# Differential attention phase: pipeline step layout reworked on all four compute engines, with the step pacing and the waits around the query/key turns renumbered to match

A Trainium2 kernel in raw Bass, reviewed for correctness before it was run.

## The reference

~~~python
import math
import jax, jax.numpy as jnp
from jax import lax
import numpy as np
D_MODEL = 1024
BATCH = 1
SEQ = 512
DEPTH = 1
RET_HEADS = 8
RET_DK = 64
RET_DV = 128
RET_CHUNK = 128
DIFF_HEADS = 8
DIFF_DK = 64
DIFF_DV = 2 * DIFF_DK
Q_BLOCK = 128
EPS = 1e-6
RET_QK = RET_HEADS * RET_DK
RET_V = RET_HEADS * RET_DV
DIFF_QK = DIFF_HEADS * 2 * DIFF_DK
DIFF_V = DIFF_HEADS * DIFF_DV
IN_SPLITS = (RET_QK, RET_QK, RET_V, RET_V, DIFF_QK, DIFF_QK, DIFF_V, DIFF_V, D_MODEL, D_MODEL)
N_IN = 2 * RET_QK + 2 * RET_V + 2 * DIFF_QK + 2 * DIFF_V + 2 * D_MODEL
def rms_norm(x, g):
    xf = x.astype(jnp.float32)
    xf = xf * lax.rsqrt(jnp.mean(xf * xf, axis=-1, keepdims=True) + EPS)
    return xf * g.astype(jnp.float32)
def retention(q, k, v):
    B, S, H, dk = q.shape
    dv = v.shape[-1]
    C = RET_CHUNK
    n = S // C
    log_gamma = jnp.log1p(-jnp.exp2(-5.0 - jnp.arange(H, dtype=jnp.float32)))
    pos = jnp.arange(C, dtype=jnp.float32)
    rel = pos[:, None] - pos[None, :]
    inner_decay = jnp.where(rel >= 0, jnp.exp(jnp.maximum(rel, 0.0)[None] * log_gamma[:, None, None]), 0.0)
    q_decay = jnp.exp((pos + 1.0)[None] * log_gamma[:, None])
    k_decay = jnp.exp((C - 1.0 - pos)[None] * log_gamma[:, None])
    chunk_decay = jnp.exp(C * log_gamma)
    def to_chunks(t):
        return t.astype(jnp.float32).reshape(B, n, C, H, t.shape[-1]).transpose(1, 0, 3, 2, 4)
    qc = to_chunks(q)
    kc = to_chunks(k) * (dk ** -0.5)
    vc = to_chunks(v)
    def step(state, inp):
        qi, ki, vi = inp
        scores = jnp.einsum('bhnd,bhmd->bhnm', qi, ki) * inner_decay
        out = (jnp.einsum('bhnm,bhme->bhne', scores, vi)
               + jnp.einsum('bhnd,bhde->bhne', qi, state) * q_decay[..., None])
        state = (state * chunk_decay[:, None, None]
                 + jnp.einsum('bhmd,bhme->bhde', ki * k_decay[..., None], vi))
        return state, out
    state0 = jnp.zeros((B, H, dk, dv), jnp.float32)
    _, out = lax.scan(step, state0, (qc, kc, vc))
    return out.transpose(1, 0, 3, 2, 4).reshape(B, S, H, dv)
def diff_attention(q, k, v, lam):
    B, S, H, _, dk = q.shape
    slopes = jnp.exp2(-8.0 * jnp.arange(1, H + 1, dtype=jnp.float32) / H)
    q = q.astype(jnp.float32) * (dk ** -0.5)
    k = k.astype(jnp.float32)
    v = v.astype(jnp.float32)
    outs = []
    for i in range(S // Q_BLOCK):
        start, end = i * Q_BLOCK, (i + 1) * Q_BLOCK
        qb = q[:, start:end]
        kb = k[:, :end]
        vb = v[:, :end]
        dist = (jnp.arange(start, end)[:, None] - jnp.arange(end)[None, :]).astype(jnp.float32)
        s = jnp.einsum('bqhjd,bkhjd->bhjqk', qb, kb) - slopes[None, :, None, None, None] * dist
        s = jnp.where(dist >= 0, s, -jnp.inf)
        p = jax.nn.softmax(s, axis=-1)
        a = p[:, :, 0] - lam * p[:, :, 1]
        outs.append(jnp.einsum('bhqk,bkhe->bqhe', a, vb))
    return jnp.concatenate(outs, axis=1)
def first_inputs(seed: int = 0) -> dict:
    key = jax.random.key(seed)
    ks = jax.random.split(key, 15)
    f32 = jnp.float32
    n = lambda k, s: jax.random.normal(k, s, f32)
    return {
        "x": n(ks[0], (BATCH, SEQ, D_MODEL)),
        "norm_g": 1.0 + 0.02 * n(ks[1], (DEPTH, D_MODEL)),
        "w_in": n(ks[2], (DEPTH, D_MODEL, N_IN)) * D_MODEL ** -0.5,
        "ret_norm_g": 1.0 + 0.02 * n(ks[3], (DEPTH, RET_V)),
        "ret_w_o": n(ks[4], (DEPTH, RET_V, D_MODEL)) * RET_V ** -0.5,
        "diff_q_norm_g": 1.0 + 0.02 * n(ks[5], (DEPTH, DIFF_DK)),
        "diff_k_norm_g": 1.0 + 0.02 * n(ks[6], (DEPTH, DIFF_DK)),
        "diff_lq1": 0.1 * n(ks[7], (DEPTH, DIFF_DK)),
        "diff_lk1": 0.1 * n(ks[8], (DEPTH, DIFF_DK)),
        "diff_lq2": 0.1 * n(ks[9], (DEPTH, DIFF_DK)),
        "diff_lk2": 0.1 * n(ks[10], (DEPTH, DIFF_DK)),
        "diff_sub_norm_g": 1.0 + 0.02 * n(ks[11], (DEPTH, DIFF_V)),
        "diff_w_o": n(ks[12], (DEPTH, DIFF_V, D_MODEL)) * DIFF_V ** -0.5,
        "w_out": n(ks[13], (DEPTH, D_MODEL, D_MODEL)) * D_MODEL ** -0.5,
    }
def first_block(x, norm_g, w_in, ret_norm_g, ret_w_o, diff_q_norm_g, diff_k_norm_g,
              diff_lq1, diff_lk1, diff_lq2, diff_lk2, diff_sub_norm_g, diff_w_o, w_out):
    B, S, _ = x.shape
    split_idx = [int(v) for v in np.cumsum(IN_SPLITS)[:-1]]
    for l in range(DEPTH):
        h = rms_norm(x, norm_g[l]).astype(x.dtype)
        z = jnp.einsum('bsd,dn->bsn', h, w_in[l])
        (q_r, k_r, v_r, gate_r, q_d, k_d, v_d, gate_d,
         mg_r, mg_d) = jnp.split(z, split_idx, axis=-1)
        o_r = retention(q_r.reshape(B, S, RET_HEADS, RET_DK),
                        k_r.reshape(B, S, RET_HEADS, RET_DK),
                        v_r.reshape(B, S, RET_HEADS, RET_DV))
        o_r = rms_norm(o_r, ret_norm_g[l].reshape(RET_HEADS, RET_DV)).reshape(B, S, RET_V)
        o_r = (o_r * jax.nn.silu(gate_r.astype(jnp.float32))).astype(x.dtype)
        y_r = jnp.einsum('bse,ed->bsd', o_r, ret_w_o[l])
        lam_init = 0.8 - 0.6 * math.exp(-0.3 * l)
        lam = (jnp.exp(jnp.sum(diff_lq1[l].astype(jnp.float32) * diff_lk1[l].astype(jnp.float32)))
               - jnp.exp(jnp.sum(diff_lq2[l].astype(jnp.float32) * diff_lk2[l].astype(jnp.float32)))
               + lam_init)
        qd = rms_norm(q_d.reshape(B, S, DIFF_HEADS, 2, DIFF_DK), diff_q_norm_g[l])
        kd = rms_norm(k_d.reshape(B, S, DIFF_HEADS, 2, DIFF_DK), diff_k_norm_g[l])
        o_d = diff_attention(qd, kd, v_d.reshape(B, S, DIFF_HEADS, DIFF_DV), lam)
        o_d = rms_norm(o_d, diff_sub_norm_g[l].reshape(DIFF_HEADS, DIFF_DV)) * (1.0 - lam_init)
        o_d = (o_d.reshape(B, S, DIFF_V) * jax.nn.silu(gate_d.astype(jnp.float32))).astype(x.dtype)
        y_d = jnp.einsum('bse,ed->bsd', o_d, diff_w_o[l])
        m = jax.nn.sigmoid(mg_r) * y_r + jax.nn.sigmoid(mg_d) * y_d
        x = (x + jnp.einsum('bsd,de->bse', m, w_out[l])).astype(x.dtype)
    return x
D_MIX = D_MODEL
A_HEAD_DIM = 64
A_HEADS = (D_MIX // 2) // A_HEAD_DIM
A_WIDTH = A_HEADS * A_HEAD_DIM
DILATED_PATTERNS = ((128, 1), (512, 4), (2048, 16))
BLOCK = 128
B_HEADS = 8
QK_NOPE_DIM = 64
QK_ROPE_DIM = 32
V_HEAD_DIM = (D_MIX - A_WIDTH) // B_HEADS
B_WIDTH = B_HEADS * V_HEAD_DIM
Q_LORA_RANK = 256
KV_LORA_RANK = 128
ROPE_THETA = 10000.0
REL_BUCKETS = 32
REL_MAX_DISTANCE = 2048
IN_SPLITS_2 = (A_WIDTH, A_WIDTH, A_WIDTH, A_WIDTH,
             Q_LORA_RANK, KV_LORA_RANK, QK_ROPE_DIM, B_WIDTH)
IN_COLS = sum(IN_SPLITS_2)
def rmsnorm(t, gain):
    tf = t.astype(jnp.float32)
    return tf * lax.rsqrt(jnp.mean(tf * tf, axis=-1, keepdims=True) + EPS) * gain.astype(jnp.float32)
def rope(t, cos, sin):
    t1, t2 = jnp.split(t, 2, axis=-1)
    return jnp.concatenate([t1 * cos - t2 * sin, t1 * sin + t2 * cos], axis=-1)
def t5_bucket(dist):
    max_exact = REL_BUCKETS // 2
    d = jnp.maximum(dist.astype(jnp.float32), 1.0)
    large = max_exact + (jnp.log(d / max_exact) / math.log(REL_MAX_DISTANCE / max_exact)
                         * (REL_BUCKETS - max_exact)).astype(jnp.int32)
    large = jnp.minimum(large, REL_BUCKETS - 1)
    return jnp.where(dist < max_exact, dist, large)
def dilated_pattern(q, k, v, rel_bias, window, dilation):
    B, S, H, D = q.shape
    steps = window // dilation
    span = dilation * BLOCK
    Sp = -(-S // span) * span
    nb = Sp // span
    pad = ((0, 0), (0, Sp - S), (0, 0), (0, 0))
    def blocks(t):
        return jnp.pad(t, pad).reshape(B, nb, BLOCK, dilation, H, D)
    def with_prev(t):
        prev = jnp.pad(t[:, :-1], ((0, 0), (1, 0), (0, 0), (0, 0), (0, 0), (0, 0)))
        return jnp.concatenate([prev, t], axis=2)
    qb = blocks(q)
    kw = with_prev(blocks(k))
    vw = with_prev(blocks(v))
    qi = jnp.arange(BLOCK)[:, None]
    ki = jnp.arange(2 * BLOCK)[None, :]
    j = qi + BLOCK - ki
    bias = rel_bias[t5_bucket(jnp.maximum(j, 0) * dilation)]
    bias = jnp.transpose(bias, (2, 0, 1)).astype(jnp.float32)
    valid = ((j >= 0) & (j <= steps))[None] & \
        ((jnp.arange(nb)[:, None, None] > 0) | (ki >= BLOCK)[None])
    s = jnp.einsum('bnqrhd,bnkrhd->bnrhqk', qb, kw) * (A_HEAD_DIM ** -0.5) + bias
    s = jnp.where(valid[None, :, None, None], s, -jnp.inf)
    m = jnp.max(s, axis=-1, keepdims=True)
    p = jnp.exp(s - m)
    den = jnp.sum(p, axis=-1)
    den_q = jnp.transpose(den, (0, 1, 4, 2, 3))
    o = jnp.einsum('bnrhqk,bnkrhd->bnqrhd', p, vw) / den_q[..., None]
    o = o.reshape(B, Sp, H, D)[:, :S]
    m = jnp.transpose(m[..., 0], (0, 1, 4, 2, 3)).reshape(B, Sp, H)[:, :S]
    den = den_q.reshape(B, Sp, H)[:, :S]
    return o, m, den
def dilated_window_attention(q, k, v, rel_bias):
    outs, log_dens = [], []
    for window, dilation in DILATED_PATTERNS:
        o, m, den = dilated_pattern(q, k, v, rel_bias, window, dilation)
        outs.append(o)
        log_dens.append(m + jnp.log(den))
    alpha = jax.nn.softmax(jnp.stack(log_dens, axis=0), axis=0)
    return jnp.sum(alpha[..., None] * jnp.stack(outs, axis=0), axis=0)
def latent_attention(c_q, c_kv, k_rope_in, positions, q_c_gain, w_uq, kv_c_gain, w_ukv,
                     qn_gain, qr_gain, kn_gain, kr_gain):
    B, S, _ = c_q.shape
    q = jnp.matmul(rmsnorm(c_q, q_c_gain), w_uq.astype(jnp.float32))
    q = q.reshape(B, S, B_HEADS, QK_NOPE_DIM + QK_ROPE_DIM)
    kv = jnp.matmul(rmsnorm(c_kv, kv_c_gain), w_ukv.astype(jnp.float32))
    kv = kv.reshape(B, S, B_HEADS, QK_NOPE_DIM + V_HEAD_DIM)
    q_nope = rmsnorm(q[..., :QK_NOPE_DIM], qn_gain)
    q_rope = rmsnorm(q[..., QK_NOPE_DIM:], qr_gain)
    k_nope = rmsnorm(kv[..., :QK_NOPE_DIM], kn_gain)
    v = kv[..., QK_NOPE_DIM:]
    k_rope = rmsnorm(k_rope_in, kr_gain)
    inv_freq = ROPE_THETA ** (-jnp.arange(0, QK_ROPE_DIM, 2, dtype=jnp.float32) / QK_ROPE_DIM)
    ang = positions.astype(jnp.float32)[..., None] * inv_freq
    cos, sin = jnp.cos(ang), jnp.sin(ang)
    q_rope = rope(q_rope, cos[:, :, None], sin[:, :, None])
    k_rope = rope(k_rope, cos, sin)
    scale = (QK_NOPE_DIM + QK_ROPE_DIM) ** -0.5
    nb = S // BLOCK
    qn_b = q_nope.reshape(B, nb, BLOCK, B_HEADS, QK_NOPE_DIM).transpose(1, 0, 2, 3, 4)
    qr_b = q_rope.reshape(B, nb, BLOCK, B_HEADS, QK_ROPE_DIM).transpose(1, 0, 2, 3, 4)
    kpos = jnp.arange(S)
    def one_block(args):
        qn, qr, i = args
        s = (jnp.einsum('bqhd,bkhd->bhqk', qn, k_nope)
             + jnp.einsum('bqhd,bkd->bhqk', qr, k_rope)) * scale
        qpos = i * BLOCK + jnp.arange(BLOCK)
        s = jnp.where((qpos[:, None] >= kpos[None, :])[None, None], s, -jnp.inf)
        p = jax.nn.softmax(s, axis=-1)
        return jnp.einsum('bhqk,bkhd->bqhd', p, v)
    o = lax.map(one_block, (qn_b, qr_b, jnp.arange(nb)))
    return o.transpose(1, 0, 2, 3, 4).reshape(B, S, B_WIDTH)
def hybrid_layer(x, positions, rel_bias, norm_gain, w_in, a_q_gain, a_k_gain, q_c_gain, w_uq,
                 kv_c_gain, w_ukv, qn_gain, qr_gain, kn_gain, kr_gain, w_out):
    B, S, _ = x.shape
    h = rmsnorm(x, norm_gain)
    proj = jnp.matmul(h, w_in.astype(jnp.float32))
    idx = np.cumsum(IN_SPLITS_2)[:-1].tolist()
    q_a, k_a, v_a, z_a, c_q, c_kv, k_rope, z_b = jnp.split(proj, idx, axis=-1)
    q_a = rmsnorm(q_a.reshape(B, S, A_HEADS, A_HEAD_DIM), a_q_gain)
    k_a = rmsnorm(k_a.reshape(B, S, A_HEADS, A_HEAD_DIM), a_k_gain)
    v_a = v_a.reshape(B, S, A_HEADS, A_HEAD_DIM)
    o_a = dilated_window_attention(q_a, k_a, v_a, rel_bias).reshape(B, S, A_WIDTH)
    o_b = latent_attention(c_q, c_kv, k_rope, positions, q_c_gain, w_uq, kv_c_gain, w_ukv,
                           qn_gain, qr_gain, kn_gain, kr_gain)
    mixed = jnp.concatenate([o_a * jax.nn.silu(z_a), o_b * jax.nn.silu(z_b)], axis=-1)
    out = jnp.matmul(mixed, w_out.astype(jnp.float32))
    return (x.astype(jnp.float32) + out).astype(x.dtype)
def second_inputs(seed: int = 0) -> dict:
    key = jax.random.key(seed)
    ks = jax.random.split(key, 18)
    f32 = jnp.float32
    def nrm(k, shape, scale):
        return jax.random.normal(k, shape, f32) * scale
    def gain(k, shape):
        return 1.0 + 0.05 * jax.random.normal(k, shape, f32)
    x = jax.random.normal(ks[0], (BATCH, SEQ, D_MODEL), f32)
    offsets = jax.random.randint(ks[1], (BATCH, 1), 0, 1024, dtype=jnp.int32)
    positions = (jnp.arange(SEQ, dtype=jnp.int32)[None, :] + offsets).astype(jnp.int32)
    return {
        "x": x,
        "positions": positions,
        "rel_bias": nrm(ks[2], (REL_BUCKETS, A_HEADS), 0.1),
        "norm_gain": gain(ks[3], (DEPTH, D_MODEL)),
        "w_in": nrm(ks[4], (DEPTH, D_MODEL, IN_COLS), D_MODEL ** -0.5),
        "a_q_gain": gain(ks[5], (DEPTH, A_HEAD_DIM)),
        "a_k_gain": gain(ks[6], (DEPTH, A_HEAD_DIM)),
        "q_c_gain": gain(ks[7], (DEPTH, Q_LORA_RANK)),
        "w_uq": nrm(ks[8], (DEPTH, Q_LORA_RANK, B_HEADS * (QK_NOPE_DIM + QK_ROPE_DIM)), Q_LORA_RANK ** -0.5),
        "kv_c_gain": gain(ks[9], (DEPTH, KV_LORA_RANK)),
        "w_ukv": nrm(ks[10], (DEPTH, KV_LORA_RANK, B_HEADS * (QK_NOPE_DIM + V_HEAD_DIM)), KV_LORA_RANK ** -0.5),
        "qn_gain": gain(ks[11], (DEPTH, QK_NOPE_DIM)),
        "qr_gain": gain(ks[12], (DEPTH, QK_ROPE_DIM)),
        "kn_gain": gain(ks[13], (DEPTH, QK_NOPE_DIM)),
        "kr_gain": gain(ks[14], (DEPTH, QK_ROPE_DIM)),
        "w_out": nrm(ks[15], (DEPTH, D_MIX, D_MODEL), D_MIX ** -0.5),
    }
def second_block(x, positions, rel_bias, norm_gain, w_in, a_q_gain, a_k_gain, q_c_gain, w_uq,
              kv_c_gain, w_ukv, qn_gain, qr_gain, kn_gain, kr_gain, w_out):
    for l in range(DEPTH):
        x = hybrid_layer(x, positions, rel_bias, norm_gain[l], w_in[l], a_q_gain[l], a_k_gain[l],
                         q_c_gain[l], w_uq[l], kv_c_gain[l], w_ukv[l], qn_gain[l], qr_gain[l],
                         kn_gain[l], kr_gain[l], w_out[l])
    return x
def setup_inputs(seed=0):
    out = dict(first_inputs(seed))
    for name, value in second_inputs(seed + 1).items():
        if name != "x":
            out[name + "_2"] = value
    return out
def reference(
    x, norm_g, w_in, ret_norm_g, ret_w_o, diff_q_norm_g, diff_k_norm_g, diff_lq1, diff_lk1,
    diff_lq2, diff_lk2, diff_sub_norm_g, diff_w_o, w_out, positions_2, rel_bias_2, norm_gain_2,
    w_in_2, a_q_gain_2, a_k_gain_2, q_c_gain_2, w_uq_2, kv_c_gain_2, w_ukv_2, qn_gain_2,
    qr_gain_2, kn_gain_2, kr_gain_2, w_out_2,
):
    x = first_block(
        x, norm_g, w_in, ret_norm_g, ret_w_o, diff_q_norm_g, diff_k_norm_g, diff_lq1, diff_lk1,
        diff_lq2, diff_lk2, diff_sub_norm_g, diff_w_o, w_out,
    )
    return second_block(
        x, positions_2, rel_bias_2, norm_gain_2, w_in_2, a_q_gain_2, a_k_gain_2, q_c_gain_2,
        w_uq_2, kv_c_gain_2, w_ukv_2, qn_gain_2, qr_gain_2, kn_gain_2, kr_gain_2, w_out_2,
    )
_drawn_inputs = setup_inputs
def setup_inputs(seed=0):
    import zlib
    import numpy as np
    out = dict(_drawn_inputs(seed))
    spreads = {}
    factors = {'norm_g': 3.206,
     'ret_norm_g': 8.0,
     'diff_q_norm_g': 8.0,
     'diff_k_norm_g': 8.0,
     'diff_lq1': 200.0,
     'diff_lk1': 53.648,
     'diff_lq2': 8.0,
     'diff_lk2': 8.0,
     'diff_sub_norm_g': 8.0,
     'rel_bias_2': 8.0,
     'norm_gain_2': 6.105,
     'a_q_gain_2': 8.0,
     'a_k_gain_2': 8.0,
     'q_c_gain_2': 8.0,
     'kv_c_gain_2': 8.0,
     'qn_gain_2': 8.0,
     'qr_gain_2': 8.0,
     'kn_gain_2': 8.0,
     'kr_gain_2': 8.0}
    for name, (base, spread) in spreads.items():
        noise = np.random.default_rng([zlib.crc32(name.encode()), seed]).standard_normal(out[name].shape)
        drawn = base * np.exp(spread * noise) if base else spread * noise
        out[name] = __import__('jax').numpy.asarray(drawn.astype(out[name].dtype))
    for name, factor in factors.items():
        out[name] = (out[name] * factor).astype(out[name].dtype)
    return out
~~~

## The kernel before

This version passed the check below.

Parts that the change does not touch are left out, as marked.

~~~python
from contextlib import ExitStack
import numpy as np
import concourse.bass as bass
from concourse import mybir
F32 = mybir.dt.float32
F32R = mybir.dt.float32r
I32 = mybir.dt.int32
ALU = mybir.AluOpType
ACT = mybir.ActivationFunctionType
AX = mybir.AxisListType
P = 128
S = 512
D = 1024
TT = S // P
KD = D // P
EPS = 1e-6
MASKED = -1.0e30
RH, RDK, RDV = 8, 64, 128
H, DK, DV = 8, 64, 128
N_IN = 9216
A_W = 512
QL, KVL, ROPE, NOPE = 256, 128, 32, 64
IN2 = 4 * A_W + QL + KVL + ROPE + A_W
LAM_INIT = 0.8 - 0.6
MLA_K = NOPE + ROPE
RAW_SLOTS, CHUNK = 2, 2
SPLIT_SLOTS = 4
NCOL = 44
TOP = 3.0e38
Z_CQ, Z_KCAT, Z_QLAT = 1536, 1536, 2304
RSQRT_MAGIC = 1597463007.0
ROUND_MAGIC = 1.5 * 2.0 ** 23
TWO_PI_PARTS = (6.28125, 0.00193023681640625, 5.0663948059082e-06, 9.8371e-10)
# ... lines 34 to 39 left out
    for i in range(2):
        g += [("w_in", 3072 + 1024 * j + 512 * i, 512, KD, "copy", 1024 * j + 512 * i) for j in range(3)]
        g += [("w_in", 6144 + 512 * i, 512, KD, "gate_d", 512 * i)]
    g += [("w_in", 8192 + 512 * i, 512, KD, "tanh", 512 * i) for i in range(2)]
    g += [("diff_w_o", 512 * i, 512, KD, "mixadd", 512 * i) for i in range(2)]
    g += [("w_out", 512 * i, 512, KD, "residual", 512 * i) for i in range(2)]
    g += [("w_in_2", 2048, 416, KD, "copy", Z_CQ)]
    g += [("w_in_2", 512 * i, 512, KD, "copy", 512 * i) for i in range(2)]
    g += [("w_uq_2", 384 * i, 384, QL // P, "copy", Z_QLAT + 384 * i) for i in range(2)]
    g += [("w_ukv_2", 512 * i, 512, KVL // P, "copykv", 512 * i) for i in range(2)]
    g += [("w_in_2", 1024, 512, KD, "copy", 1024)]
    g += [("w_in_2", 1536, 512, KD, "gateT", 0), ("w_in_2", 2464, 512, KD, "gateT", 512)]
    g += [("w_out_2", 512 * i, 512, KD, "residual", 512 * i) for i in range(2)]
    return g
GROUPS = plan()
NG = len(GROUPS)
NK = [g[3] for g in GROUPS]
SLAB0 = [sum(NK[:i]) for i in range(NG)]
GROUP_OF = [g for g in range(NG) for _ in range(NK[g])]
CHUNKS = [(g, k, min(CHUNK, NK[g] - k)) for g in range(NG) for k in range(0, NK[g], CHUNK)]
CHUNK_OF = [c for c, (_, _, n) in enumerate(CHUNKS) for _ in range(n)]
CHUNK_START = [SLAB0[g] + k for g, k, _ in CHUNKS]
BY_ACT = [g[4] in ("copy", "copykv", "tanh") for g in GROUPS]
G_RET_OUT, G_DIFF_OUT, G_OUT, G_LAYER2, G_UQ, G_UKV, G_OUT2 = 8, 20, 22, 24, 27, 29, 34
G_ROW, G_LAM, G_RET0, G_RET, G_LAT, G_CT, G_KHEADS, G_QHEADS, G_ATT2 = 1, 2, 3, 4, 24, 25, 30, 31, 33
G_QD, G_DIFF, G_DIFF0, G_DIFF1 = 10, 13, 13, 19
HEAD_NORM = {10: 0, 11: 1024, 14: 512, 15: 1536, 25: 0, 26: 512}
TURNED = {0: ("x", "h", 0), G_RET_OUT: ("o", "o", 8), G_DIFF_OUT: ("o", "o", 16), G_OUT: ("m", "h", 41),
          G_LAYER2: ("x", "h", 24)}
TURN0 = {g: KD * i for i, g in enumerate(TURNED)}
EARLY = (G_RET_OUT, G_DIFF_OUT, G_OUT)
DIFF_FIRST, DIFF_SECOND, DIFF_THIRD, DIFF_LAST = 10, 116, 160, 208
def diff_due(v):
    if v < DIFF_FIRST:
        return 0
    if v < DIFF_SECOND:
        return 36 * (v - DIFF_FIRST + 1) // (DIFF_SECOND - DIFF_FIRST)
    if v < DIFF_THIRD:
        return 36 + 22 * (v - DIFF_SECOND + 1) // (DIFF_THIRD - DIFF_SECOND)
    return min(86, 58 + 28 * (v - DIFF_THIRD + 1) // (DIFF_LAST - DIFF_THIRD))
ATT_STEPS, ATT_WAIT, ATT_SLOTS = 71, 6, 58
def att_due(v):
    if v < ATT_WAIT:
        return 0
    return min(ATT_STEPS, -(-ATT_STEPS * (v + 1 - ATT_WAIT) // (ATT_SLOTS - ATT_WAIT)))
def att_jobs():
    jobs = [("q", 0, 0), ("q", 0, 1), ("s", 0)]
    for n in range(ATT_STEPS):
        if n + 1 < 64:
            jobs.append(("s", n + 1))
        if 0 <= n - 3 < 64:
            jobs.append(("t", n - 3))
        if turned_at(n) is not None:
            jobs.append(("q", *turned_at(n)))
    return jobs
def turned_at(n):
    h = (n + 6) // 4
    if n % 4 not in (0, 2) or h >= 16 or (h < 8 and h % 2):
        return None
    return (h // 2 if h < 8 else h - 4, int(n % 4 == 0))
def in_diff(g):
    return G_DIFF0 <= g <= G_DIFF1
def in_att(g):
    return G_ATT2 <= g <= G_OUT2
def in_steps(g):
    return in_diff(g) or in_att(g)
def normed_in(g):
    return in_diff(g) and g - 1 in HEAD_NORM and g - 1 > G_DIFF
NORMED_INPUT = [g[0] in ("w_in", "w_in_2") for g in GROUPS]
def shape_constants():
    f = np.float32
    lg = np.log1p(-np.exp2(f(-5.0) - np.arange(RH, dtype=f))).astype(f)
    pos = np.arange(P, dtype=f)
    rel = pos[None, :] - pos[:, None]
    decay_t = np.where(rel[None] >= 0, np.exp(np.maximum(rel, 0)[None] * lg[:, None, None]), 0).astype(f)
    k_decay = np.exp((P - 1.0 - pos)[:, None] * lg[None]).astype(f)
# ... lines 116 to 130 left out
    small = np.concatenate([k_decay, q_decay, chunk_cols, np.tile(inv_freq[None], (P, 1))], 1).astype(f)
    return {
# ... lines 133 to 136 left out
        "c_logc": np.tile(logc[None], (H, 1)).astype(f),
    }
def build(nc, a):
    with ExitStack() as ctx:
        def sb(name, shape, dt, scope=ctx):
            return scope.enter_context(nc.sbuf_tensor(name, shape, dt))
        def sem(name):
            return ctx.enter_context(nc.semaphore(name))
# ... lines 145 to 220 left out
        bias_dram = nc.dram_tensor("bias_dram", [H, 640], F32)
        Z = [ctx.enter_context(nc.psum_tensor(f"Z{i}", [P, 512], F32)) for i in range(4)]
        A = [ctx.enter_context(nc.psum_tensor(f"A{i}", [P, 512], F32)) for i in range(4)]
# ... lines 224 to 248 left out
        p_by_act, p_by_dve = sem("p_by_act"), sem("p_by_dve")
        k_roped, k_cat, qk_out = sem("k_roped"), sem("k_cat"), sem("qk_out")
        p_t, p_hi, p_lo, o_mm, o_out = sem("p_t"), sem("p_hi"), sem("p_lo"), sem("o_mm"), sem("o_out")
        trig_in, trig, latent = sem("trig_in"), sem("trig"), sem("latent")
        dve_chain, pool_chain = sem("dve_chain"), sem("pool_chain")
# ... lines 254 to 266 left out
        DIFF = dict(n0=0, u0=0, j0=0, heads=H, jobs=H, J=2, e=128)
        ATT2 = dict(n0=32, u0=8, j0=8, heads=2 * H, jobs=H // 2 + H, J=1, e=64)
        LAG = 2
# ... lines 270 to 287 left out
        jobs2 = att_jobs()
        bank2 = {job: A[j % 3] for j, job in enumerate(jobs2)}
        def pair_queries(p):
            return (q2_hi, q2_lo) if p % 2 else (qT_hi, qT_lo)
# ... lines 292 to 382 left out
        def _(act):
# ... lines 384 to 443 left out
            def retention(stage):
# ... lines 445 to 456 left out
                    turned_q(0)
                if stage == 2:
                    turned_k(0)
                if stage == 3:
                    turned_k(1)
                if stage == 5:
                    turned_q(1)
                for p in range(1, pairs + 1) if stage == KD else ():
                    if p + 1 < pairs:
                        turned_k(p + 1)
                    for hh in range(2):
                        h = 2 * (p - 1) + hh
                        act.wait_ge(r_i, 2 * p)
                        act.copy(o_sb[:, :, RDV * h:RDV * (h + 1)],
                                 Z[hh][:, :].rearrange("p (t e) -> p t e", t=TT)).then_inc(r_xe, 1)
                        if hh == 0 and p + 1 < pairs:
                            turned_q(p + 1)
            def diff_qk(w, i):
                act.wait_ge(qk_t, 2 * w + i + 1)
                if w:
                    act.wait_ge(qk_lo, 2 * w + i - 1)
                act.activation(qk_f[:, i, :], diff_qk_bank(w, i)[:, :], ACT.Copy,
                               scale=gains(DIFF, w)[i]).then_inc(qk_out, 1)
                act.wait_ge(qk_out, 2 * w + i + 1)
                act.copy((qT_hi, kT_hi)[i][:, w % 2, :], qk_f[:, i, :]).then_inc(qk_hi, 1)
            def diff():
                N = 4 * H
                for n in range(N + 4):
                    h, i = divmod(n, 4)
                    if n < N:
                        for j in range(2):
                            act.wait_ge(s_max, 2 * n + j + 1)
                            p = prob_at(DIFF, j, n, P * (i + 1))
                            act.activation(p, p, ACT.Exp, bias=nmax[:, j, n:n + 1], scale=-1.0,
                                           accum_out=rsum[:, n, j:j + 1]).then_inc(s_exp, 1)
                    yield
                    if i in (1, 2) and h + 1 < H:
                        diff_qk(h + 1, i - 1)
                        yield
                    if i == 2 and n >= 6:
                        hd = (n - 6) // 4
                        act.wait_ge(o_mm, 4 * hd + 4)
                        for t in range(TT):
                            c = 32 + H * t + hd
                            act.activation(prob[:, 1, 0, P * t:P * (t + 1)], A[3][:, DV * t:DV * (t + 1)], ACT.Square,
                                           accum_out=stat[:, c:c + 1]).then_inc(o_squared, 1)
                    yield
            def att_qk(w, i):
                job, K = ATT2["j0"] + w, rows_of(ATT2, w)
                src, gain = bank2["q", w, i], gains(ATT2, w)[i]
                act.wait_ge(qk_t, 2 * job + i + 1)
                if i == 0 and w < H // 2:
                    for hh in range(2):
                        rows = slice(DK * hh, DK * (hh + 1))
                        last = act.activation(pair_queries(w)[0][rows, hh, :], src[rows, :], ACT.Copy, scale=gain[rows, :])
                    last.then_inc(qk_hi, 1)
                    return
                act.activation((qT_hi, kT_hi)[i][0:K, w % 2, :], src[0:K, :], ACT.Copy, scale=gain).then_inc(qk_hi, 1)
            def split_pair(p):
                act.wait_ge(head_gated, p + 1)
                slab_freed(act, SLAB0[G_ATT2] + p)
                act.copy(hT_hi[:, p, :], gateT[:, p, :]).then_inc(pair_hi, 1)
            def attention():
                ph, N = ATT2, 8 * H
                for n in range(ATT_STEPS):
                    h, i = divmod(n, 4)
                    if 0 <= n - 4 < N and n % 2 == 0:
                        m = n - 4
                        wm = P * (m % 4 + 1)
                        act.wait_ge(p_t, ph["n0"] + m + 1)
                        if m >= 4:
                            act.wait_ge(o_mm, ph["n0"] + m - 3)
                        act.copy(pT[:, m % 4, 0:wm], bank2["t", m][:, 0:wm]).then_inc(p_by_act, 1)
                    if n < N:
                        p0 = prob_at(ph, 0, n, P * (i + 1))
# ... lines 532 to 538 left out
                    if n >= 14 and n % 8 == 6:
                        split_pair((n - 14) // 8)
                    yield
            def att_slot(g, k, steps):
                v = TT * (KD * (g - G_ATT2) + k)
# ... lines 544 to 550 left out
            def diff_slot(g, k, steps):
                s, v = SLAB0[g] + k, TT * (KD * (g - G_DIFF0) + k)
                hi(s + 3)
                if g == G_DIFF0 and k == 1:
                    diff_qk(0, 0)
                    diff_qk(0, 1)
                if g + 1 in EARLY and k >= 4:
                    turned(turn_dst[TURNED[g + 1][1]][0][:, k - 4, :], turn_gain(g + 1, k - 4))
# ... lines 559 to 566 left out
            for g in range(NG + 1):
                n = NK[g] if g < NG else 0
                for k in range(0 if g and in_steps(g - 1) else min(n, 2)):
                    if g == 0:
                        turned(hT_hi[:, k, :], turn_gain(g, k))
# ... lines 572 to 635 left out
        def _(pool):
# ... lines 637 to 702 left out
                    if step < TT:
                        q, f = q4[:, t, :, 0:NOPE], rstd[:, 8 * t:8 * t + 8].unsqueeze(2).broadcast_to([P, H, NOPE])
                    elif step < 2 * TT:
                        q, f = rope[:, t, :, :], rstd[:, 32 + 8 * t:40 + 8 * t].unsqueeze(2).broadcast_to([P, H, ROPE])
                    else:
                        q, f = rope[:, t, :, :], rope_g[:, 0, :].unsqueeze(1).broadcast_to([P, H, ROPE])
                    link(pool.tensor_tensor(q, q, f, ALU.mult))
                    return
                out, x, y, op = ((a1, t1, sin, ALU.mult), (a2, t2, sin, ALU.mult), (t1, t1, cos, ALU.mult),
                                 (t2, t2, cos, ALU.mult), (t1, t1, a2, ALU.subtract), (t2, t2, a1, ALU.add))[step - 3 * TT]
                last = pool.tensor_tensor(out, x, y, op)
                if step < 3 * TT + 5:
                    link(last)
                else:
                    last.then_inc(q_latent, 1)
            def diff_bias(h):
                if h >= 2:
                    pool.wait_ge(s_max, 8 * (h - 1))
                else:
                    pool.wait_ge(sq_used, RH + 2 * TT)
                pool.tensor_scalar(bias[:, h % 2, :], dist[:, :], 2.0 ** -h, 0.5, ALU.mult,
                                   ALU.mult).then_inc(bias_r, 1)
            def diff_qk(w, i):
                pool.wait_ge(qk_hi, 2 * w + i + 1)
                hi_, lo_ = ((qT_hi, qT_lo), (kT_hi, kT_lo))[i]
                pool.tensor_tensor(lo_[:, w % 2, :], qk_f[:, i, :], hi_[:, w % 2, :], ALU.subtract).then_inc(qk_lo, 1)
            def diff():
                N = 4 * H
                for n in range(N + 4):
                    h, i = divmod(n, 4)
                    if 1 <= n < N + 1:
                        m = n - 1
                        pool.wait_ge(s_inv, m + 1)
                        p1 = prob_at(DIFF, 1, m, P * (m % 4 + 1))
                        pool.tensor_scalar(p1, p1, rinv[:, m, 1:2], lam[:, 0:1], ALU.mult, ALU.mult).then_inc(s_scaled, 1)
                    yield
                    if i in (1, 2) and h + 1 < H:
                        yield
                        diff_qk(h + 1, i - 1)
                    if i == 2 and h + 1 < H:
                        diff_bias(h + 1)
                    yield
            def split_pair(p):
                pool.wait_ge(pair_hi, p + 1)
                pool.tensor_tensor(hT_lo[:, p, :], gateT[:, p, :], hT_hi[:, p, :], ALU.subtract).then_inc(pair_lo, 1)
            def attention():
                ph, N = ATT2, 8 * H
                for n in range(ATT_STEPS):
                    h, i = divmod(n, 4)
                    if 10 <= n < 19:
                        latent_queries(2 * n - 20)
                        latent_queries(2 * n - 19)
                    if 0 <= n - 2 < N:
                        m = n - 2
                        pool.wait_ge(s_inv, ph["n0"] + m + 1)
                        p0 = prob_at(ph, 0, m, P * (m % 4 + 1))
                        pool.tensor_scalar(p0, p0, rinv[:, m % 32, 0:1], 0.5, ALU.mult, ALU.mult).then_inc(s_scaled, 1)
                    if n >= 14 and n % 8 == 6:
                        split_pair((n - 14) // 8)
                    yield
            def att_slot(g, k, steps):
                v = TT * (KD * (g - G_ATT2) + k)
                for t in range(TT):
                    if t == 1:
                        lo(SLAB0[g] + k + 3)
                    for _ in range(att_due(v + t) - att_due(v + t - 1)):
                        next(steps)
            def diff_slot(g, k, steps):
                v = TT * (KD * (g - G_DIFF0) + k)
                lo(SLAB0[g] + k + 3)
                if g == G_DIFF0 and k == 1:
                    diff_bias(0)
                    diff_qk(0, 0)
                    diff_qk(0, 1)
                for half in range(2):
                    if normed_in(g) and k < 2:
# ... lines 779 to 784 left out
            for g in range(NG + 1):
                n = NK[g] if g < NG else 0
                for k in range(0 if g and in_steps(g - 1) else min(n, 3)):
                    lo(SLAB0[g] + k)
                    if g == G_UQ + 1:
# ... lines 790 to 824 left out
        def _(dve):
# ... lines 826 to 867 left out
            def head_scale(c0):
                dve.wait_ge(sq_used, count["sq"])
                link(dve.tensor_scalar(rs_a[:, 0:32], stat[:, 0:32], 1.0 / DK, EPS, ALU.mult, ALU.add))
                for part in range(4):
                    rsqrt(32, (part,))
                    if part < 3:
                        yield
                for t in range(TT):
                    yield
                    zz = z_sb[:, t, c0:c0 + 512].rearrange("p (h e) -> p h e", h=8)
                    dve.tensor_tensor(zz, zz, rstd[:, 8 * t:8 * t + 8].unsqueeze(2).broadcast_to([P, 8, DK]),
                                      ALU.mult).then_inc(head_normed, 1)
                yield
            def head_norm(c0, buf=bias):
                for t in range(TT):
# ... lines 883 to 923 left out
            def take_gates(g, lag):
                k0 = GROUPS[g][5] // P
                for t in range(TT + lag):
# ... lines 927 to 931 left out
                    if t >= lag:
# ... lines 933 to 935 left out
                        dve.scalar_tensor_tensor(gt, tmp[:, (t - lag) % 2, :], 1.0, gt, ALU.add,
                                                 ALU.mult).then_inc(th_used, 1)
                    yield
            def diff_heads_normed(half):
                n = H // 2 * (half + 1)
# ... lines 941 to 945 left out
                for part in range(4):
                    rsqrt(16, (part,))
                    if part < 3:
                        yield
                r4 = rstd[:, 0:16].rearrange("p (t h) -> p t h", t=TT)
                link(dve.tensor_tensor(r4, r4, rms[:, 0, 0, :].unsqueeze(2).broadcast_to([P, TT, H // 2]), ALU.mult))
                for t in range(TT):
                    yield
                    o = o_sb[:, t, 512 * half:512 * half + 512].rearrange("p (h e) -> p h e", h=H // 2)
                    r = rstd[:, 4 * t:4 * t + 4].unsqueeze(2).broadcast_to([P, H // 2, DV])
                    dve.tensor_tensor(o, o, r, ALU.mult).then_inc(o_normed, 1)
                yield
            def scale_heads():
                dve.wait_ge(sq_used, count["sq"])
# ... lines 960 to 1018 left out
            def diff():
                N = 4 * H
                for n in range(N + 4):
                    h, i = divmod(n, 4)
                    if 1 <= n < N + 1:
                        dve.wait_ge(s_exp, 2 * n)
                        dve.reciprocal(rinv[:, n - 1, 0:2], rsum[:, n - 1, 0:2]).then_inc(s_inv, 1)
                    if n < N:
                        w = P * (i + 1)
                        if i == 0:
                            dve.wait_ge(bias_r, h + 1)
                        if n >= 4:
                            dve.wait_ge(p_t, n - 3)
                        for j in range(2):
                            dve.wait_ge(s_mm, 2 * n + j + 1)
                            dve.tensor_tensor_reduce(prob_at(DIFF, j, n, w), A[j][:, 0:w], bias[:, h % 2, S - w:S], -1.0,
                                                     TOP, ALU.add, ALU.min, nmax[:, j, n:n + 1]).then_inc(s_max, 1)
                    if 0 <= n - LAG < N:
                        m = n - LAG
                        wm = P * (m % 4 + 1)
                        dve.wait_ge(p_t, m + 1)
                        if m >= 4:
                            dve.wait_ge(o_mm, m - 3)
                        dve.tensor_copy(pT[:, m % 4, 0:wm], A[2][:, 0:wm]).then_inc(p_lo, 1)
                    if i == 3 and n >= 7:
                        hd = h - 1
                        dve.wait_ge(o_squared, TT * (hd + 1))
                        if hd % (H // 2) == 0:
                            dve.wait_ge(z_by_dve, dve_evacs[(G_DIFF0 + 4 if hd else G_DIFF0) + 1])
                        o = o_sb[:, :, DV * hd:DV * (hd + 1)]
                        dve.tensor_tensor(o, A[3][:, :].rearrange("p (t e) -> p t e", t=TT), o,
                                          ALU.mult).then_inc(o_out, 1)
                    if 1 <= n < N + 1:
                        m = n - 1
                        wm = P * (m % 4 + 1)
                        dve.wait_ge(s_scaled, m + 1)
                        p0 = prob_at(DIFF, 0, m, wm)
                        dve.scalar_tensor_tensor(p0, p0, rinv[:, m, 0:1], prob_at(DIFF, 1, m, wm), ALU.mult,
                                                 ALU.add).then_inc(s_comb, 1)
                    yield
                    if i in (1, 2) and h + 1 < H:
                        yield
                    yield
            def diff_slot(g, k, steps, norms):
                v = TT * (KD * (g - G_DIFF0) + k)
                for t in range(TT):
                    if normed_in(g) and 2 <= TT * k + t <= 8 and t % 2 == 0:
                        head_sums(2 * k + t // 2 - 1, squares_d)
                    for _ in range(diff_due(v + t) - diff_due(v + t - 1)):
                        next(steps)
                    if normed_in(g) and k in (3, 4):
                        next(norms[g])
                    if g == G_DIFF0 + 4 and k in (5, 6):
                        next(norms["first"])
                    if g == G_DIFF1 and k in (5, 6):
                        next(norms["second"])
                    if k == KD - 1:
                        take(g, t)
                if g + 1 in EARLY and k >= 4:
                    d_hi, d_lo = turn_dst[TURNED[g + 1][1]]
                    turned(d_lo[:, k - 4, :], d_hi[:, k - 4, :], turn_gain(g + 1, k - 4))
            def att_qk(w, i):
                job, K = ATT2["j0"] + w, rows_of(ATT2, w)
                src, gain = bank2["q", w, i], gains(ATT2, w)[i]
                dve.wait_ge(qk_hi, 2 * job + i + 1)
                if i == 0 and w < H // 2:
                    q_hi, q_lo = pair_queries(w)
                    for hh in range(2):
                        rows = slice(DK * hh, DK * (hh + 1))
                        last = dve.scalar_tensor_tensor(q_lo[rows, hh, :], src[rows, :], gain[rows, :], q_hi[rows, hh, :],
                                                        ALU.mult, ALU.subtract)
                    last.then_inc(qk_lo, 1)
                    return
                lo_, hi_ = ((qT_lo, qT_hi), (kT_lo, kT_hi))[i]
                dve.scalar_tensor_tensor(lo_[0:K, w % 2, :], src[0:K, :], gain, hi_[0:K, w % 2, :],
                                         ALU.mult, ALU.subtract).then_inc(qk_lo, 1)
            def query_zeros():
                for part in (*pair_queries(0), *pair_queries(1)):
# ... lines 1097 to 1102 left out
            def attention(late):
                ph, N = ATT2, 8 * H
                def scores(n):
                    h, i = divmod(n, 4)
                    w = P * (i + 1)
# ... lines 1108 to 1116 left out
                    dve.tensor_tensor_reduce(prob_at(ph, 0, n, w), bank2["s", n][:, 0:w], b, -1.0, TOP,
                                             ALU.add, ALU.min, nmax[:, 0, n % 32:n % 32 + 1]).then_inc(s_max, 1)
                for n in range(ATT_STEPS):
                    if n >= 2 and turned_at(n - 2):
                        att_qk(*turned_at(n - 2))
                    if n < N:
                        scores(n)
                    if 0 <= n - 4 < N and n % 2:
                        m = n - 4
# ... lines 1126 to 1136 left out
                    if n >= 13 and n % 8 == 5:
# ... lines 1138 to 1140 left out
                        dve.tensor_tensor(gate, A[3][:, :], gate, ALU.mult).then_inc(head_gated, 1)
                    yield
            def att_slot(g, k, steps, gates):
                v = TT * (KD * (g - G_ATT2) + k)
# ... lines 1145 to 1165 left out
            def latent_start():
# ... lines 1167 to 1172 left out
                for part in TWO_PI_PARTS:
                    link(dve.scalar_tensor_tensor(ang, turns, -part, ang, ALU.mult, ALU.add))
                link(dve.tensor_scalar(ang, ang, -3.1415925, 3.1415925, ALU.max, ALU.min))
                link(dve.scalar_tensor_tensor(bias[:, 1, 64:128], ang, -1.0, ang, ALU.mult, ALU.min))
                dve.tensor_scalar(bias[:, 1, 64:128], bias[:, 1, 64:128], 1.5707963267948966, None,
                                  ALU.add).then_inc(trig_in, 1)
# ... lines 1179 to 1210 left out
            def late_norms():
                query_sums(6)
                yield
                query_sums(7)
                yield
                for part in range(4):
                    query_norms(part)
                    yield
            def latent_norms():
                dve.wait_ge(sq_used, count["sq"])
# ... lines 1221 to 1305 left out
        def _(pe):
# ... lines 1307 to 1319 left out
            def retention(stage):
                pairs = RH // 2
                def turn_pair(job):
                    p = job // 2
                    i = int(job == turn_job("k", p))
                    if job:
                        pe.wait_ge(r_turned, job)
                    if job >= 3:
                        pe.wait_ge(r_sf, job // 2)
                    for t in range(TT):
                        last = pe.transpose(A[2][:, P * t:P * (t + 1)],
                                            z_ret[:, t, 512 * i + P * p:512 * i + P * (p + 1)], ident[:, :])
                    last.then_inc(r_t, 1)
                def scores(p):
                    q = ret_queries(p)
                    pe.wait_ge(r_turned, 2 * p + 2)
# ... lines 1336 to 1359 left out
                if stage == 3:
                    pe.wait_ge(row_ready, 1)
                    scores(0)
                    turn_pair(2)
                if stage == 4:
                    pe.wait_ge(z_by_act, act_evacs[G_RET0])
                    updates(0)
                if stage == 5:
                    turn_pair(3)
                if stage == 7:
                    updates(1)
                for p in range(1, pairs + 1) if stage == KD else ():
                    if p < pairs:
                        scores(p)
                    po = p - 1
                    v, q = ret_values(po), ret_queries(po)
                    pe.wait_ge(z_by_act, act_evacs[G_RET + 1])
                    if po:
                        pe.wait_ge(r_xe, 2 * po)
                    for c in range(TT):
                        if c % 2 == 0:
                            pe.wait_ge(r_pf, 2 * po + c // 2 + 1)
                        for hh in range(2):
                            last = pe.matmul(Z[hh][:, P * c:P * (c + 1)], ret_f[:, po % 2, c // 2, c % 2, hh, :],
                                             v[:, c, P * hh:P * (hh + 1)], start=True, stop=True)
                        if c % 2:
                            last.then_inc(r_i, 1)
                    if p + 1 < pairs:
                        turn_pair(2 * p + 2)
                    pe.wait_ge(r_sf, po + 1)
                    for hh in range(2):
                        if po:
                            pe.wait_ge(r_o, 2 * po - 1 + hh)
                        for c in range(1, TT):
                            cc = slice(P * c, P * (c + 1))
                            last = pe.matmul(Z[2 + hh][:, cc], q[:, hh, cc], st_f[:, po % 2, c - 1, :], start=True, stop=True)
                        last.then_inc(r_x, 1)
                    if p + 1 < pairs:
                        turn_pair(2 * p + 3)
                        updates(p + 1)
            def diff_turn(w, i):
                c0 = q_cols(DIFF, w)[i]
                if 4 * w - 4 + i > 0:
                    pe.wait_ge(p_lo, 4 * w - 4 + i)
                if w == H // 2:
                    pe.wait_ge(head_normed, 12 + 4 * i)
                for t in range(TT):
                    last = pe.transpose(diff_qk_bank(w, i)[:, P * t:P * (t + 1)], z_sb[:, t, c0:c0 + P], ident[:, :])
                last.then_inc(qk_t, 1)
            def diff():
                N = 4 * H
                def scores(n):
                    h, i = divmod(n, 4)
                    w, qq = P * (i + 1), slice(P * i, P * (i + 1))
                    pe.wait_ge(qk_lo, 2 * h + 2)
                    if n:
                        pe.wait_ge(s_max, 2 * n)
                    for q, k, first, done in ((qT_hi, kT_hi, True, False), (qT_hi, kT_lo, False, False),
                                              (qT_lo, kT_hi, False, True)):
                        for j in range(2):
                            rows = slice(DK * j, DK * (j + 1))
                            last = pe.matmul(A[j][:, 0:w], q[rows, h % 2, qq], k[rows, h % 2, 0:w], start=first, stop=done)
                            if done:
                                last.then_inc(s_mm, 1)
                def outputs(m):
                    hm, im = divmod(m, 4)
                    pe.wait_ge(p_lo, m + 1)
                    pe.wait_ge(z_by_act, act_evacs[G_DIFF0 if hm < H // 2 else G_DIFF0 + 4])
                    if im == 0 and hm:
                        pe.wait_ge(o_out, hm)
                    v = v_cols(DIFF, hm)
                    for kb in range(im + 1):
                        kk = slice(P * kb, P * (kb + 1))
                        last = pe.matmul(A[3][:, DV * im:DV * (im + 1)], pT[:, m % 4, kk], v[:, kb, :],
                                         start=kb == 0, stop=kb == im)
                    last.then_inc(o_mm, 1)
                def turn_probs(m):
                    pe.wait_ge(s_comb, m + 1)
                    if m:
                        pe.wait_ge(p_lo, m)
                    job, mi = divmod(m + 1, 4)
                    if mi in (1, 2) and job + 1 < H:
                        pe.wait_ge(qk_out, 2 * job + 2 + mi)
                    for kb in range(m % 4 + 1):
                        kk = slice(P * kb, P * (kb + 1))
                        last = pe.transpose(A[2][:, kk], prob_at(DIFF, 0, m, S)[:, kk], ident[:, :])
                    last.then_inc(p_t, 1)
                pe.wait_ge(lam_ready, 1)
                scores(0)
                for n in range(N + 4):
                    h, i = divmod(n, 4)
                    if 0 <= n - LAG < N:
                        turn_probs(n - LAG)
                    if 0 <= n - 3 < N and i != 3:
                        outputs(n - 3)
                    yield
                    if i in (1, 2) and h + 1 < H:
                        diff_turn(h + 1, i - 1)
                        yield
                    if n + 1 < N:
                        scores(n + 1)
                    if 0 <= n - 3 < N and i == 3:
                        outputs(n - 3)
                    yield
            def bank_freed(job):
                j = jobs2.index(job) - 3
                if j < 0:
                    return
                kind, i = jobs2[j][0], jobs2[j][-1]
                if kind == "s":
                    pe.wait_ge(s_max, set_count(ATT2, i) + 1)
                elif kind == "q":
                    pe.wait_ge(qk_lo, 2 * (ATT2["j0"] + jobs2[j][1]) + i + 1)
                elif i % 2:
                    pe.wait_ge(p_by_dve, i // 2 + 1)
                else:
                    pe.wait_ge(p_by_act, i // 2 + 1)
            def att_qk(w, i):
                K, c0 = rows_of(ATT2, w), q_cols(ATT2, w)[i]
                bank_freed(("q", w, i))
                for t in range(TT):
                    last = pe.transpose(bank2["q", w, i][0:K, P * t:P * (t + 1)], z_sb[:, t, c0:c0 + K], ident[:, :])
                last.then_inc(qk_t, 1)
            def attention():
                ph, e, N = ATT2, 64, 8 * H
                def scores(n):
                    h, i = divmod(n, 4)
                    w, job = P * (i + 1), job_of(ph, h)
                    pe.wait_ge(qk_lo, 2 * (ph["j0"] + job) + 2)
                    bank_freed(("s", n))
                    qq = slice(P * i, P * (i + 1))
                    if h < H:
                        q_hi, q_lo = (part[:, h % 2, qq] for part in pair_queries(job))
                    else:
                        q_hi, q_lo = (part[0:MLA_K, job % 2, qq] for part in (qT_hi, qT_lo))
                    rows = slice(0, P if h < H else MLA_K)
                    last = mm3(bank2["s", n][:, 0:w], q_hi, q_lo, kT_hi[rows, job % 2, 0:w], kT_lo[rows, job % 2, 0:w],
                               True, True)
                    last.then_inc(s_mm, 1)
# ... lines 1499 to 1511 left out
                def turn_probs(m):
# ... lines 1513 to 1517 left out
                    last.then_inc(p_t, 1)
                scores(0)
                for n in range(ATT_STEPS):
                    if n + 1 < N:
                        scores(n + 1)
                    if 0 <= n - 3 < N:
                        turn_probs(n - 3)
# ... lines 1525 to 1529 left out
                    if 0 <= n - 5 < N:
                        outputs(n - 5)
                    yield
            def turn_when_ready(g, k):
                half = k // 4
# ... lines 1535 to 1548 left out
            def project(g):
# ... lines 1550 to 1558 left out
                for k in range(nk):
# ... lines 1560 to 1564 left out
                    if k == 1 and g == G_DIFF0:
                        pe.wait_ge(head_normed, 8)
                        diff_turn(0, 0)
                        diff_turn(0, 1)
                    if g == G_ATT2 - 1 and k >= 6:
                        pe.wait_ge(head_normed, 24)
# ... lines 1571 to 1626 left out
def kernel(**inputs):
# ... lines 1628 to 1649 left out
    args = {n: nc.dram_tensor(f"in_{n}", v.shape, mybir.dt.from_np(v.dtype), kind="ExternalInput").ap()
            for n, v in arrays.items()}
    args["out"] = nc.dram_tensor("out", (1, S, D), F32, kind="ExternalOutput").ap()
# ... lines 1653 to 1656 left out
~~~

## The change

The differential attention is issued as generator steps that are interleaved with the weight projections. The change drops the two extra steps that each head but the last spent on turning the next head's queries and keys, so every block takes two steps and the phase takes 72 instead of 86. The turns move one block earlier (`i in (0, 1)`), and PE issues `scores(n + 1)` at the front of a block so that the DVE reductions start sooner. `diff_due` and the `p_lo` and `qk_out` waits are renumbered for the new positions.

~~~diff
--- before.py
+++ after.py
@@ -72,12 +72,12 @@
 def diff_due(v):
     if v < DIFF_FIRST:
         return 0
     if v < DIFF_SECOND:
-        return 36 * (v - DIFF_FIRST + 1) // (DIFF_SECOND - DIFF_FIRST)
+        return 27 * (v - DIFF_FIRST + 1) // (DIFF_SECOND - DIFF_FIRST)
     if v < DIFF_THIRD:
-        return 36 + 22 * (v - DIFF_SECOND + 1) // (DIFF_THIRD - DIFF_SECOND)
-    return min(86, 58 + 28 * (v - DIFF_THIRD + 1) // (DIFF_LAST - DIFF_THIRD))
+        return 27 + 19 * (v - DIFF_SECOND + 1) // (DIFF_THIRD - DIFF_SECOND)
+    return min(72, 46 + 26 * (v - DIFF_THIRD + 1) // (DIFF_LAST - DIFF_THIRD))
 ATT_STEPS, ATT_WAIT, ATT_SLOTS = 71, 6, 58
 def att_due(v):
     if v < ATT_WAIT:
         return 0
@@ -489,11 +489,10 @@
                             p = prob_at(DIFF, j, n, P * (i + 1))
                             act.activation(p, p, ACT.Exp, bias=nmax[:, j, n:n + 1], scale=-1.0,
                                            accum_out=rsum[:, n, j:j + 1]).then_inc(s_exp, 1)
                     yield
-                    if i in (1, 2) and h + 1 < H:
-                        diff_qk(h + 1, i - 1)
-                        yield
+                    if i in (0, 1) and h + 1 < H:
+                        diff_qk(h + 1, i)
                     if i == 2 and n >= 6:
                         hd = (n - 6) // 4
                         act.wait_ge(o_mm, 4 * hd + 4)
                         for t in range(TT):
@@ -735,11 +734,10 @@
                         pool.wait_ge(s_inv, m + 1)
                         p1 = prob_at(DIFF, 1, m, P * (m % 4 + 1))
                         pool.tensor_scalar(p1, p1, rinv[:, m, 1:2], lam[:, 0:1], ALU.mult, ALU.mult).then_inc(s_scaled, 1)
                     yield
-                    if i in (1, 2) and h + 1 < H:
-                        yield
-                        diff_qk(h + 1, i - 1)
+                    if i in (0, 1) and h + 1 < H:
+                        diff_qk(h + 1, i)
                     if i == 2 and h + 1 < H:
                         diff_bias(h + 1)
                     yield
             def split_pair(p):
@@ -1055,10 +1053,8 @@
                         p0 = prob_at(DIFF, 0, m, wm)
                         dve.scalar_tensor_tensor(p0, p0, rinv[:, m, 0:1], prob_at(DIFF, 1, m, wm), ALU.mult,
                                                  ALU.add).then_inc(s_comb, 1)
                     yield
-                    if i in (1, 2) and h + 1 < H:
-                        yield
                     yield
             def diff_slot(g, k, steps, norms):
                 v = TT * (KD * (g - G_DIFF0) + k)
                 for t in range(TT):
@@ -1398,10 +1394,10 @@
                         turn_pair(2 * p + 3)
                         updates(p + 1)
             def diff_turn(w, i):
                 c0 = q_cols(DIFF, w)[i]
-                if 4 * w - 4 + i > 0:
-                    pe.wait_ge(p_lo, 4 * w - 4 + i)
+                if 4 * w - 5 + i > 0:
+                    pe.wait_ge(p_lo, 4 * w - 5 + i)
                 if w == H // 2:
                     pe.wait_ge(head_normed, 12 + 4 * i)
                 for t in range(TT):
                     last = pe.transpose(diff_qk_bank(w, i)[:, P * t:P * (t + 1)], z_sb[:, t, c0:c0 + P], ident[:, :])
@@ -1437,28 +1433,27 @@
                     pe.wait_ge(s_comb, m + 1)
                     if m:
                         pe.wait_ge(p_lo, m)
                     job, mi = divmod(m + 1, 4)
-                    if mi in (1, 2) and job + 1 < H:
-                        pe.wait_ge(qk_out, 2 * job + 2 + mi)
+                    if mi in (0, 1) and job + 1 < H:
+                        pe.wait_ge(qk_out, 2 * job + 3 + mi)
                     for kb in range(m % 4 + 1):
                         kk = slice(P * kb, P * (kb + 1))
                         last = pe.transpose(A[2][:, kk], prob_at(DIFF, 0, m, S)[:, kk], ident[:, :])
                     last.then_inc(p_t, 1)
                 pe.wait_ge(lam_ready, 1)
                 scores(0)
                 for n in range(N + 4):
                     h, i = divmod(n, 4)
+                    if n + 1 < N:
+                        scores(n + 1)
                     if 0 <= n - LAG < N:
                         turn_probs(n - LAG)
                     if 0 <= n - 3 < N and i != 3:
                         outputs(n - 3)
                     yield
-                    if i in (1, 2) and h + 1 < H:
-                        diff_turn(h + 1, i - 1)
-                        yield
-                    if n + 1 < N:
-                        scores(n + 1)
+                    if i in (0, 1) and h + 1 < H:
+                        diff_turn(h + 1, i)
                     if 0 <= n - 3 < N and i == 3:
                         outputs(n - 3)
                     yield
             def bank_freed(job):
~~~

## The check

The check is the build for the chip, then a run in the instruction-level simulator with its race detector on. The run must end, and the outputs must be finite and agree with the reference within bounds. The ways it can end:

A. it passes
B. a data race: two accesses to the same memory (SBUF, PSUM or DRAM) that nothing orders, a PSUM bank conflict among them
C. a semaphore race: a wait that different increments can meet, or an increment or clear that is not ordered with a wait and can change what the wait sees
D. deadlock or hang: instructions wait on each other for ever, whether the build finds the cycle, the simulator stops, or the run times out
E. NaN or inf turns up in an output or on the way
F. wrong values: finite, but they differ from the reference by more than the check allows
G. a read of memory that was never written or still holds another tile's data, or an access out of bounds
H. the build refuses the kernel: no space, an operand or instruction that the hardware rules do not allow, or a check of the builder such as low-precision accumulation
I. the chip stops the program with an error

## The review, before the run

**Step counts.** Every generator now yields twice for n = 0..35, which is 72. `diff_due(207)` = 46 + 26·48//48 = 72, and it is 27 at v = 115 and 46 at v = 159. All four engines agree, and the steps end before the `k >= 4` turns of group 19 (v ≥ 208).

**A[2], steady state (w ≥ 2).** A[2] is shared by `turn_probs` and, judging from the waits, by `diff_turn` for w ≥ 1. `diff_qk_bank` itself is not shown.
- `diff_turn(w, 0)` at n = 4w−4 follows `turn_probs(4w-6)` and waits for p_lo 4w−5. This is right.
- `turn_probs(4w-5)` at n = 4w−3 has mi = 0 and waits for qk_out 2w+1, so ACT has read the queries.
- `diff_turn(w, 1)` waits for p_lo 4w−4, the copy of those probabilities.
- `turn_probs(4w-4)` has mi = 1 and waits for qk_out 2w+2. This is right.

So, w = 4 apart (there the wait for head_normed 16 orders it too), ACT's read of turn 0 is ordered before turn 1 only through the `turn_probs` between them.

**A[2], first trip (w = 1).** `diff_turn(1, 0)` is now at n = 0 and `diff_turn(1, 1)` at n = 1. At n = 1, `if 0 <= n - LAG < N` is false (n − 2 = −1), so no `turn_probs` runs and no qk_out wait is issued. `if 4 * w - 5 + i > 0` gives 0 for w = 1, i = 1, so there is no p_lo wait either.

PE therefore overwrites A[2] with the turned keys, and nothing shown makes it wait for ACT's `act.activation(qk_f[:, i, :], diff_qk_bank(w, i)[:, :], ACT.Copy, ...)` of the queries, which signals qk_out 3. Before the change the second turn was at n = 2, behind `turn_probs(0)`, which waited for qk_out 3.

Indirect orderings:
- `scores(2)` waits for qk_lo 2 (head 0) and s_max 4. DVE's reductions for n = 1 follow only s_exp 2, which ACT signals before `diff_qk(1, 0)`.
- The turns fall at v = 17 and v = 25, slabs 4 and 6 of one group, so no Z-bank hand-over lies between them.
- `hi(s + 3)` for slab 6 is issued in ACT's slot 3, before the read in slot 4. Pool's `lo` is placed alike.
- qk_hi 3 and qk_lo 3 do follow the read, but PE first needs qk_lo 4, for `scores(4)` at n = 3.

In time the read probably finishes well before v = 25, so the values may be right. It is still a PE write and an ACT read of one PSUM bank with no happens-before edge. The Trainium skill's "PSUM — Partial Sum Buffer" says such accesses must be guarded by semaphore per bank and quadrant. This place deserves the least trust.

**Checked and found safe**
- A[0]/A[1]: `scores(n + 1)` still waits for s_max 2(n+1), which DVE signals before it waits for p_t n−1, so moving it forward makes no cycle.
- qk_f: ACT's wait for qk_lo 2w+i−1 covers Pool's previous read.
- qT/kT halves: head w−2's scores precede the turn on PE, and qk_t carries that.
- A[3]: o_mm, o_squared and o_out keep their order. The Square scratch `prob[:, 1, 0]` is covered by the same order of o_squared, o_out and o_mm.
- pT and bias: waits unchanged and sufficient.
- head_normed 16 is produced by DVE at v = 115, and `diff_turn(4, 1)` is step 28 at v = 118.
- Second-half gates (v ≤ 159) precede DVE step 47 at v = 161. The first-half norm starts at v = 148, after step 39 at v = 143.
- Deadlock: every wait targets an equal or earlier step, and within equal steps the order is acyclic.
- Numerics, shapes and dtypes are unchanged.

Chances: A 6%, B 87%, C 1%, D 2%, E 0.5%, F 2%, G 1%, H 0.3%, I 0.2%.

Forecast: B.

## The result

The version failed with a data race.

~~~text
PsumBankConflict: PSUM bank conflict (core 0): PE WRITE(A2) and the earlier Activation READ(A2) both use PSUM bank 6, partitions 0-31, and nothing orders them: the earlier instruction is Activation instruction #205 and engine PE is only synchronized with Activation instructions through #203. Two engines may not access one 2048-byte PSUM bank within the same 32-partition quadrant at the same time, reads included and whether or not their bytes overlap (here partitions 0-127 on Activation and 0-127 on PE): the bank is one single-ported RAM per partition and the hardware does not arbitrate. On trn2 the NEFF runs to completion and NRT reports TRAINIUM_NC_ERROR_TYPE_PSUM_COLLISION (NRT_EXEC_COMPLETED_WITH_ERR, code 1004), a colliding read can return corrupted data and a colliding Activation or DVE write is mostly dropped; measured for every pairing of a PE write, an Activation read or write and a DVE read or write in one block, clean across quadrants and across banks. Order the two with a semaphore wait, or put them on different banks. (neuron-cc's scheduler fences such pairs, in a pass concourse does not run; Tile serializes the accesses to each PSUM bank.)
Prior Instruction I-922 : ACT Activation wait:S[qk_lo]>=1 out=[dt.float32@qk_f_set:[[1024, 128], [1, 512]]] in=[dt.float32@A2_set:[[512, 128], [1, 512]], 0, dt.float32@cols_set+35:[[44, 128], [1, 1]], 0] func=ActivationFunctionType.Copy  update:S[qk_out]++1
Current Instruction I-6801 :  PE Matmult out=[dt.float32@A2_set:[[512, 128], [1, 128]]] in=[dt.float32@ident_set:[[128, 128], [1, 128]], dt.float32@z_sb_set+1152:[[12288, 128], [1, 128]]] start_tensor_calc=True stop_tensor_calc=True is_transpose=True tile_size=(128, 128) tile_position=(0, 0) 
~~~

## The repair

A later version passed the same check. Against the failing version:

~~~diff
--- before.py
+++ after.py
@@ -1389,18 +1389,20 @@
                         for c in range(1, TT):
                             cc = slice(P * c, P * (c + 1))
                             last = pe.matmul(Z[2 + hh][:, cc], q[:, hh, cc], st_f[:, po % 2, c - 1, :], start=True, stop=True)
                         last.then_inc(r_x, 1)
                     if p + 1 < pairs:
                         turn_pair(2 * p + 3)
                         updates(p + 1)
             def diff_turn(w, i):
                 c0 = q_cols(DIFF, w)[i]
+                if w:
+                    pe.wait_ge(qk_out, 2 * w + i)
                 if 4 * w - 5 + i > 0:
                     pe.wait_ge(p_lo, 4 * w - 5 + i)
                 if w == H // 2:
                     pe.wait_ge(head_normed, 12 + 4 * i)
                 for t in range(TT):
                     last = pe.transpose(diff_qk_bank(w, i)[:, P * t:P * (t + 1)], z_sb[:, t, c0:c0 + P], ident[:, :])
                 last.then_inc(qk_t, 1)
             def diff():
                 N = 4 * H
~~~

## Why

**The fault.** `diff_turn(w, i)` on PE transposes queries (i = 0) or keys (i = 1) of head w into a PSUM bank. ACT's `diff_qk(w, i)` then reads that bank and signals `qk_out`. The tool message shows that both turns of head 1 use A2. The change moved the turns one block earlier, to `if i in (0, 1) and h + 1 < H:`, but `diff_turn` has no wait of its own for ACT's previous read. It relied on the `turn_probs` that stands between two turns.

**The two instructions.**
- The Activation waits for `S[qk_lo]>=1`. In `diff_qk` the wait is 2w + i − 1, so w = 1 and i = 0: the read of head 1's turned queries, which makes `qk_out` 3.
- The PE instruction reads `z_sb_set+1152`. The keys are copied to columns from 1024 on (`1024 * j + 512 * i` with j = 1), and head 1 begins 128 further. This is the t = 0 transpose of `diff_turn(1, 1)`.

**The order on PE.**
- n = 0: `scores(1)`, then `diff_turn(1, 0)` writes A2.
- n = 1: `scores(2)`. Then `if 0 <= n - LAG < N:` has n − 2 = −1, so no `turn_probs` runs. `diff_turn(1, 1)` follows.
- Its own guard, `if 4 * w - 5 + i > 0:`, gives 4 − 5 + 1 = 0, so no `p_lo` wait is issued either.

PE therefore reaches the second turn without any wait that implies `qk_out` 3. `scores(2)` waits for `qk_lo` 2 and `s_max` 4, and both can be met before ACT's read. This agrees with the tool: the read is Activation #205, and PE is synchronized only through #203.

Before the change, the second turn stood at n = 2, behind `turn_probs(0)`. That call has m + 1 = 1, so job 0 and mi 1, and it waited for `qk_out` 2·0 + 2 + 1 = 3. In the failing version the renumbered wait is right for every later head: `turn_probs(4w-5)` waits for `qk_out` 2(w−1) + 3 = 2w + 1. For w = 1 that would be `turn_probs(-1)`, which does not exist.

**The repair.** The two added lines are

`if w:`
`pe.wait_ge(qk_out, 2 * w + i)`

For (1, 1) this waits for `qk_out` 3, exactly the missing edge. The increment is attached to the ACT instruction that reads the bank, so the wait orders the read before the overwrite. It is a cure and not a silenced check, and the repaired version passed.

The same line adds nothing new elsewhere:
- (1, 0) waits for 2, which `scores(0)` already implied through `qk_lo` 2.
- (w, 1) for w ≥ 2 repeats the wait in `turn_probs(4w-5)`.
- (w, 0) for w ≥ 2 repeats the 2w that `turn_probs(4w-8)` waits for.

No cycle is seen, and the repaired run ended: ACT's read for (1, 0) itself waits for `qk_t` 3 from the turn at n = 0 and `qk_lo` 1 from head 0, and the exponentials in front of it on ACT wait for `s_max` 2, which rests on `scores(0)`.

The new `diff_due` numbers, the removed yields and the earlier `scores(n + 1)` are kept by the repair and have nothing to do with the missing edge.

**Not settled.** The checker reports a missing order, not an overlap in time. No run shows whether the failing version would have given wrong numbers.

## On a chip

It could do harm: the Trainium skill's "PSUM — Partial Sum Buffer" says the hardware does not arbitrate between a TensorE write and a ScalarE read of one bank and quadrant, that the run then ends with status 1004, and that colliding reads mostly return wrong data. Harm needs the keys' transpose to start before ACT has finished reading the queries. Nothing shown times the two on a chip, so how often that would happen is open.

## The review in hindsight

The review was right, and it named the instruction pair that the tool later reported. The deciding step was to treat the first trip apart from the steady state. It first established that, w = 4 apart, ACT's read of turn 0 "is ordered before turn 1 only through the `turn_probs` between them". It then put n = 1 into `if 0 <= n - LAG < N` and w = 1, i = 1 into `if 4 * w - 5 + i > 0`, and found that neither wait is issued.

It also went through the indirect paths (`scores(2)`, `qk_lo`, `s_max`, the Z banks, `hi` and `lo`) before it called the pair unordered. That mattered, because any one of them could have supplied the edge. It took the use of A[2] by `diff_turn` from the pattern of waits and said so; the tool message confirms it for head 1.

Its remark that the values may still be right was kept apart from the question of order, and the run leaves that remark open.

## What to carry to other kernels

When a pipelined step is moved earlier, work out its first trips again with numbers: a wait that lives in a neighbouring stage disappears on every trip where that stage has not started. A guard such as `> 0` on a renumbered count deserves the same test at the smallest index. A producer that writes over a PSUM bank is safer with its own wait on the last reader's completion, by bank and quadrant, than with one borrowed from the stage that usually stands in between.
